# A change to a kernel

A Trainium2 kernel in Tile for eight cores. Each change is traced through the code before it is run; then its result is given, and at the end why.

## The inputs

From the reference program:

~~~python
D_MODEL = 1024
BATCH = 1
SEQ = 512
DEPTH = 1
PLE_DIM = 256
ROPE_THETA = 500000.0
EPS = 1e-6
NEG_INF = -1e30
MIX_WIDTH = D_MODEL
MLA_V_DIM = 64
MLA_NOPE_DIM = 64
MLA_ROPE_DIM = 32
MLA_QK_DIM = MLA_NOPE_DIM + MLA_ROPE_DIM
MLA_WIDTH = MIX_WIDTH // 2
MLA_HEADS = MLA_WIDTH // MLA_V_DIM
MLA_Q_RANK = 3 * D_MODEL // 8
MLA_KV_RANK = 4 * MLA_V_DIM
Q_BLOCK = 128
DIL_HEAD_DIM = 64
DIL_WIDTH = MIX_WIDTH - MLA_WIDTH
DIL_HEADS = DIL_WIDTH // DIL_HEAD_DIM
DIL_ROT_DIM = DIL_HEAD_DIM // 4
DIL_PATTERNS = ((128, 1), (512, 4), (2048, 16))
IN_SPLITS = (MLA_Q_RANK, MLA_KV_RANK, MLA_ROPE_DIM, DIL_WIDTH, DIL_WIDTH, DIL_WIDTH)
IN_WIDTH = sum(IN_SPLITS)
PEER_KEYS = 128
PEER_EXPERTS = PEER_KEYS * PEER_KEYS
PEER_HEADS = 8
PEER_QDIM = 128
PEER_HALF = PEER_QDIM // 2
PEER_TOPK = 16
PEER_CHUNK = 128
kernel_name = "hybrid_mla_dilswa_peer_encoder"
_first_inputs = setup_float32
_narrow_inputs = setup_float32
~~~

The reference program's inputs, by name, type and shape, before any split over the cores:

~~~text
x: bfloat16 [1, 512, 1024]
p: bfloat16 [1, 1, 512, 256]
g_mix: bfloat16 [1, 1024]
w_in: bfloat16 [1, 1024, 2208]
g_cq: bfloat16 [1, 384]
w_uq: bfloat16 [1, 384, 768]
g_ckv: bfloat16 [1, 256]
w_ukv: bfloat16 [1, 256, 1024]
g_out_mla: bfloat16 [1, 512]
g_out_dil: bfloat16 [1, 512]
w_out: bfloat16 [1, 1024, 1024]
g_ffn: bfloat16 [1, 1024]
w_peer_q: bfloat16 [1, 1024, 1024]
peer_keys1: bfloat16 [1, 128, 64]
peer_keys2: bfloat16 [1, 128, 64]
peer_u: bfloat16 [1, 16384, 1024]
peer_v: bfloat16 [1, 16384, 1024]
g_ple: bfloat16 [1, 1024]
w_ple_gate: bfloat16 [1, 1024, 1024]
w_ple_proj: bfloat16 [1, 256, 1024]
g_final: bfloat16 [1024]
~~~

## The kernel

This version passes the check below. Parts that the changes do not touch are left out, as marked.

~~~python
import numpy as np
import ml_dtypes
import concourse.bass as bass
from concourse import mybir
BF = mybir.dt.bfloat16
HF = mybir.dt.float16
F32 = mybir.dt.float32
I32 = mybir.dt.int32
ACT = mybir.ActivationFunctionType
ALU = mybir.AluOpType
AX = mybir.AxisListType
EPS = 1e-6
ALL = ("core_a", "core_b", "hbm")
GROUPS = [list(range(8))]
NEG = -30000.0
def input_shard_spec():
    return {
        "x": (None, ALL, None),
        "w_uq": (None, None, ALL),
        "w_ukv": (None, None, ALL),
        "w_peer_q": (None, None, ALL),
        "peer_u": (None, ALL, None),
        "peer_v": (None, ALL, None),
        "p": (None, None, ALL, None),
    }
def _mult(d):
    d = np.abs(d)
    c = (d <= 64).astype(np.float32)
    c += ((d % 4 == 0) & (d <= 256)).astype(np.float32)
    c += (d % 16 == 0).astype(np.float32)
    return c
def _rope_t(seq, rot):
    inv = 500000.0 ** (-np.arange(0, rot, 2, dtype=np.float32) / rot)
    ang = (np.arange(seq, dtype=np.float32)[:, None] * inv[None, :].astype(np.float32)).T
    c, s = np.cos(ang), np.sin(ang)
    return np.concatenate([c, c], 0), np.concatenate([-s, s], 0)
def kernel(tc, ins, outs):
# ... lines 38 to 41 left out
    def pack(parts):
        cols, offs, o = [], {}, 0
        for nm, a in parts:
            a = np.ascontiguousarray(a).view(np.uint16).reshape(128, -1)
            cols.append(a)
            offs[nm] = (o, o + a.shape[1])
            o += a.shape[1]
        return np.concatenate(cols, 1).view(bf), offs, o
# ... lines 50 to 73 left out
    NCAND = code.size
    sel = (pidx[:, None] % 16 == np.arange(16)[None, :]).astype(bf)
    cc_, offc, ncol = pack([("code", np.tile(code.astype(np.int32), (128, 1))),
# ... lines 77 to 82 left out
    with (tc.sbuf_pool(name="cst", bufs=1) as cp, tc.psum_pool(name="psum", bufs=1) as pp,
          tc.manual_schedule(engines=order)):
        nc.scalar.preload_act_table_set("natural_log_exp_and_others")
        SYNC = mybir.DependencyInfo(mybir.DependencyClass.Sync, mybir.DependencyReason.SCHED_ONLY)
        def ps(shape, dt, tag, name):
            return pp.tile(shape, dt, tag=tag, bufs={"mm": 4, "tr": 2, "u": 2}[tag], name=name)
        uT = cp.tile([128, 16, 8, 128], BF, name="uT")
        vsb = cp.tile([128, 16, 1024], BF, name="vsb")
        wq = cp.tile([128, 8, 128], BF, name="wq")
        wpl = cp.tile([128, 8, 1024], BF, name="wpl")
        cat = cp.tile([128, na], BF, name="cat")
        cct = cp.tile([128, ncol], BF, name="cct")
        gmix = cp.tile([128, 8], F32, name="gmix")
        gcol = cp.tile([128, 37], F32, name="gcol")
        hT = cp.tile([128, 8, 64], F32, name="hT")
        xnT = cp.tile([128, 8, 64], HF, name="xnT")
        pproj = cp.tile([128, 8, 64], F32, name="pproj")
        halves = cp.tile([128, 128], BF, name="halves")
        ones = cp.tile([128, 128], BF, name="ones")
        iotaM = cp.tile([128, 128, 16], BF, name="iotaM")
        iotai = cp.tile([128, 128], I32, name="iotai")
        iotar = cp.tile([128, 16, 16], BF, name="iotar")
        epst = cp.tile([128, 4], F32, name="epst")
        one = cp.tile([128, 1], F32, name="one")
        nc.vector.memset(one[:], 1.0)
        EPSC = {1024: 0, 384: 1, 256: 2, 512: 3}
        for n, c in EPSC.items():
            nc.vector.memset(epst[:, c:c + 1], n * EPS)
        def a_(nm, dt=BF):
            o0, o1 = offa[nm]
            return cat[:, o0:o1].bitcast(dt) if dt != BF else cat[:, o0:o1]
        def c_(nm, dt=BF):
            o0, o1 = offc[nm]
            return cct[:, o0:o1].bitcast(dt) if dt != BF else cct[:, o0:o1]
        def stat_r(dst, parts, n, ssp, nm):
            for i, (lh, a) in enumerate(parts):
                nc.tensor.matmul(ssp, lhsT=lh, rhs=a, start=(i == 0), stop=(i == len(parts) - 1))
            nc.scalar.activation(dst, ssp, ACT.Ln, bias=epst[:, EPSC[n]:EPSC[n] + 1])
            nc.scalar.activation(dst, dst, ACT.Exp, scale=-0.5)
        def bc(ap, k):
            return ap.unsqueeze(1).broadcast_to([128, k, ap.shape[-1]])
        def gb(cols, t):
            return cols.unsqueeze(2).broadcast_to([128, cols.shape[-1], t])
        with tc.sbuf_pool(name="front", bufs=1) as fp:
            xo = fp.tile([64, 1024], BF, name="xo")
            nc.sync.dma_start(out=xo[:], in_=x[0, :, :])
            growa = fp.tile([8, 128], BF, name="growa")
            nc.scalar.dma_start(out=growa[:], in_=ins["g_mix"][0, :].rearrange("(k p) -> k p", p=128))
            growc = fp.tile([5, 128], BF, name="growc")
            for o0, o1, nm in ((0, 3, "g_cq"), (3, 5, "g_ckv")):
                nc.scalar.dma_start(out=growc[o0:o1, :], in_=ins[nm][0, :].rearrange("(k p) -> k p", p=128))
            nc.sync.dma_start(out=cat[:], in_=ca_d[:, :])
            wc = fp.tile([128, 8, 672], BF, name="wc")
# ... lines 136 to 139 left out
            wd = fp.tile([128, 8, 192], BF, name="wd")
# ... lines 141 to 144 left out
            ropeo_t = fp.tile([96, 128], F32, name="ropeo_t")
            nc.scalar.dma_start(out=ropeo_t[64:96, :], in_=ropeo_d[bass.ds(pid, 1), :, :].rearrange("a p c -> (a p) c"))
            grow = fp.tile([32, 128], BF, name="grow")
            G_FFN, G_PLE, G_FIN, G_CQ, G_CKV, G_OUT = 0, 8, 16, 24, 27, 29
            bg = []
            def bload(o, i):
                d = nc.sync.dma_start(out=o, in_=i)
                if len(bg) >= 4:
                    tc.add_manual_dep(d.ins, bg[-4].ins.name, SYNC, reason="few loads in flight")
                bg.append(d)
            def gload(o, nm, p):
                nc.sync.dma_start(out=o, in_=(ins[nm][0, :] if nm != "g_final" else ins[nm][:]).rearrange(
                    "(k p) -> k p", p=p))
            cbt = fp.tile([128, nb], BF, name="cbt")
            dcs = fp.tile([128, 2, 512], HF, name="dcs")
            rms = fp.tile([96, 2, 512], HF, name="rms")
# ... lines 161 to 165 left out
            tbneg = fp.tile([128, nb], BF, name="tbneg")
            bload(tbneg[:], cn_d[:, :])
            wcl.append(bg[-1])
            wuq = fp.tile([128, 3, 96], BF, name="wuq")
            bload(wuq[:], ins["w_uq"][0, :, :].rearrange("(k p) c -> p k c", p=128))
            wcl.append(bg[-1])
            wur = fp.tile([128, 3, 96], BF, name="wur")
            nc.vector.memset(wur[:, :, 0:64], 0.0)
            wukv = fp.tile([128, 2, 128], BF, name="wukv")
            bload(wukv[:], ins["w_ukv"][0, :, :].rearrange("(k p) c -> p k c", p=128))
# ... lines 176 to 178 left out
            gload(grow[0:8, :], "g_ffn", 128)
            gload(grow[8:16, :], "g_ple", 128)
            gload(grow[16:24, :], "g_final", 128)
            wout = fp.tile([128, 8, 1024], BF, name="wout")
            pu, pv = ins["peer_u"], ins["peer_v"]
            def load_u(e):
                bload(vsb[:, e, :], pu[0, 128 * e:128 * e + 128, :])
            load_u(0)
            load_u(1)
            bload(cbt[:], cb_d[:, :])
            load_u(2)
            load_u(3)
            after_c = len(bg)
            for e in range(4, 11):
                load_u(e)
            for hf in range(2):
                for r4 in range(2):
                    b0 = 512 * hf + 256 * r4
                    bload(wout[64 * hf:64 * hf + 64, 4 * r4:4 * r4 + 4, :],
                          ins["w_out"][0, b0:b0 + 256, :].rearrange("(r p) f -> p r f", p=64))
            after_o = len(bg)
            for e in range(11, 16):
                load_u(e)
            kk = cp.tile([128, 128], BF, name="kk")
            bload(kk[:, 0:64], ins["peer_keys1"][0, :, :])
            bload(kk[:, 64:128], ins["peer_keys2"][0, :, :])
            bload(wq[:], ins["w_peer_q"][0, :, :].rearrange("(k p) c -> p k c", p=128))
            po = cp.tile([64, 256], BF, name="po")
            bload(po[:], ins["p"][0, 0, :, :])
            wpr = cp.tile([128, 2, 1024], BF, name="wpr")
            bload(wpr[:], ins["w_ple_proj"][0, :, :].rearrange("(k p) c -> p k c", p=128))
            bload(cct[:], cc_d[:, :])
            bg_o = len(bg)
            identh, ident = a_("identh", HF), a_("ident")
            identf = cp.tile([128, 128], F32, name="identf")
            nc.vector.memset(ones[:], 1.0)
            nc.vector.memset(halves[:], 0.0)
            nc.vector.memset(halves[0:64, 0:64], 1.0)
            nc.vector.memset(halves[64:128, 64:128], 1.0)
            dum = fp.tile([128, 512], BF, name="dum")
            nc.gpsimd.memset(dum[:], 0.0)
            def warm(n, tag="u"):
                w = ps([128, 512], F32, tag, f"warm{len(warmed)}")
                warmed.append(w)
                for _ in range(n):
                    nc.tensor.matmul(w[:], lhsT=ones[:], rhs=dum[:], start=True, stop=True)
            warmed = []
            csend = fp.tile([128, 6, 64], HF, name="csend")
            nc.vector.memset(csend[:, 5, :], 0.0)
            vd = fp.tile([128, 4, 128], HF, name="vd")
            nc.vector.memset(vd[:, :, 0:64], 1.0)
            vm = fp.tile([128, 4, 128], HF, name="vm")
            nc.vector.memset(vm[:, :, 64:128], 1.0)
            gps = ps([128, 8], BF, "u", "gpsa")
            nc.tensor.transpose(gps[:], growa[:], ident[0:8, 0:8])
            nc.vector.tensor_scalar(gmix[:], gps[:], 32.0, None, ALU.mult)
            tp = ps([128, 8, 64], BF, "tr", "tp_xo")
            for k in range(8):
                nc.tensor.transpose(tp[:, k, :], xo[:, 128 * k:128 * k + 128], ident[0:64, 0:64])
            sq = fp.tile([128, 8, 64], BF, tag="sq", bufs=2, name="sq0")
            xraw = fp.tile([128, 8, 64], BF, name="xraw")
            nc.vector.tensor_copy(xraw[:], tp[:])
            nc.vector.tensor_tensor(sq[:], xraw[:], xraw[:], ALU.mult)
            xg = fp.tile([128, 8, 64], F32, tag="xg", bufs=2, name="xg0")
            nc.vector.tensor_tensor(xg[:], xraw[:], gb(gmix[:], 64), ALU.mult)
            r0 = fp.tile([128, 64], F32, name="r0")
            ssp = ps([128, 64], F32, "u", "ss0")
            stat_r(r0[:], [(ones[:], sq[:, k, :]) for k in range(8)], 1024, ssp[:], "0")
            xoT = fp.tile([128, 8, 64], HF, name="xoT")
            X0 = cp.tile([128, 8, 8, 64], HF, name="X0", tag="XT")
            for n in range(2):
                ks = slice(4 * n, 4 * n + 4)
                xodone = nc.vector.tensor_tensor(xoT[:, ks, :], xg[:, ks, :], bc(r0[:], 4), ALU.mult)
                with tc.collective(replica_groups=GROUPS, shared_outs=[X0[:, ks, :, :]], sems=1, stream="xo"[n]) as cc:
                    inc = cc.remote_dma_broadcast_einops(
                        X0[:, ks, :, :], xoT[:, ks, :], remote_sem=cc.sems[0], repeat="R p k f -> S p k R f")
                    cc.wait_inc(cc.sems[0], inc, acquire=[X0[:, ks, :, :]])
            for d in wcl[2:]:
                tc.add_manual_dep(d.ins, xodone.ins.name, SYNC, reason="behind the broadcast of x")
            gpc = ps([128, 37], BF, "u", "gpsc")
            nc.tensor.transpose(gpc[:, 0:5], growc[:], ident[0:5, 0:5])
            warm(10)
            nc.gpsimd.iota(iotaM[:], pattern=[[1, 128], [0, 16]], base=0, channel_multiplier=0,
                           allow_small_or_imprecise_dtypes=True)
            nc.gpsimd.iota(iotai[:], pattern=[[1, 128]], base=0, channel_multiplier=0)
            nc.gpsimd.iota(iotar[:], pattern=[[1, 16], [0, 16]], base=0, channel_multiplier=0,
                           allow_small_or_imprecise_dtypes=True)
            t1 = cbt[:]
            for o0, o1, n in ((24, 27, 384), (27, 29, 256)):
                nc.vector.tensor_scalar(gcol[:, o0:o1], gpc[:, o0 - 24:o1 - 24], float(n) ** 0.5, None, ALU.mult)
            nc.vector.tensor_copy(wur[:, :, 64:80], wuq[:, :, 80:96])
            nc.vector.tensor_copy(wur[:, :, 80:96], wuq[:, :, 64:80])
            osend = fp.tile([128, 512], HF, name="osend")
            class Head:
                pass
            def head(masked, nm):
                hd = Head()
                hd.masked, hd.nm = masked, nm
                hd.PT = fp.tile([128, 4, 4, 128], HF, name="PT" + nm)
                hd.P, hd.d, hd.O = {}, {}, {}
                return hd
            def score(hd, i):
                S = ps([128, 512], F32, "mm", f"S{hd.nm}{i}")
                nc.tensor.matmul(S[:], lhsT=hd.q[:, 128 * i:128 * i + 128], rhs=hd.k[:, :], start=True,
                                 stop=not hd.masked)
                if hd.masked:
                    nc.tensor.matmul(S[:], lhsT=ident, rhs=tbneg[:, 128 * (3 - i):128 * (3 - i) + 512],
                                     start=False, stop=True)
                exps(hd, i, S)
            def exps(hd, i, S):
                m = fp.tile([128, 1], F32, tag="m", name=f"m{hd.nm}{i}", bufs=4)
                nc.vector.tensor_reduce(m[:], S[:], AX.X, ALU.max, negate=True)
                P = fp.tile([128, 512], HF, tag="P", name=f"P{hd.nm}{i}", bufs=4)
                if hd.masked:
                    nc.scalar.activation(P[:], S[:], ACT.Exp, bias=m[:])
                else:
                    d = fp.tile([128, 1], F32, tag="d", name=f"d{hd.nm}{i}", bufs=4)
                    nc.scalar.activation(P[:], S[:], ACT.Exp, bias=m[:], accum_out=d[:])
                    hd.d[i] = d
                hd.P[i] = P
            def scale(hd, i):
                d, P = hd.d[i], hd.P[i]
                nc.vector.reciprocal(d[:], d[:])
                nc.vector.tensor_scalar(P[:], P[:], d[:], None, ALU.mult)
            def turn(hd, i):
                pt = ps([128, 4, 128], HF, "tr", f"pt{hd.nm}{i}")
                for kt in range(4):
                    nc.tensor.transpose(pt[:, 3 - kt, :], hd.P[i][:, 128 * kt:128 * kt + 128], identh)
                if hd.masked:
                    nc.vector.tensor_tensor(
                        hd.PT[:, :, i, :], pt[:],
                        t1[:, 128 * i:128 * i + 512].rearrange("p (a b) -> p a b", a=4), ALU.mult)
                elif i % 2 == 0:
                    nc.scalar.copy(hd.PT[:, :, i, :], pt[:])
                else:
                    nc.vector.tensor_copy(hd.PT[:, :, i, :], pt[:])
            def gather(hd, i):
                if i % 2 == 0:
                    hd.O[i // 2] = ps([128, 2, 128], F32, "u", f"O{hd.nm}{i}")
                for kt in range(4):
                    nc.tensor.matmul(hd.O[i // 2][:, i % 2, :], lhsT=hd.v[:, kt, :], rhs=hd.PT[:, 3 - kt, i, :],
                                     start=(kt == 0), stop=(kt == 3))
            def denom(hd, osl, dsl):
                hd.rec = fp.tile([128, 2, 256], F32, name="rec" + hd.nm, tag="r" + hd.nm)
                for n in range(2):
                    nc.scalar.activation(hd.rec[osl, n, :].rearrange("p (a b) -> p a b", a=2), hd.O[n][dsl, :, :], ACT.Ln)
                nc.scalar.activation(hd.rec[osl, :, :], hd.rec[osl, :, :], ACT.Exp, scale=-1.0)
            def settle(hd, osl):
                for n in range(2):
                    nc.vector.tensor_tensor(
                        osend[osl, 256 * n:256 * n + 256].rearrange("p (a b) -> p a b", a=2), hd.O[n][osl, :, :],
                        hd.rec[osl, n, :].rearrange("p (a b) -> p a b", a=2), ALU.mult)
            def turn_u(e, act=False):
                tpu = ps([128, 8, 128], BF, "u", f"tpu{e}")
                for k in range(8):
                    nc.tensor.transpose(tpu[:, k, :], vsb[:, e, 128 * k:128 * k + 128], ident)
                if act:
                    nc.scalar.copy(uT[:, e, :, :], tpu[:])
                else:
                    nc.vector.tensor_scalar(uT[:, e, :, :].bitcast(I32), tpu[:].bitcast(I32), 0, None, ALU.bitwise_or)
            D, M = head(True, "d"), head(False, "m")
            D.v, M.v = vd, vm
            qkp = ps([128, 512], F32, "mm", "qkp")
            for k in range(8):
                nc.tensor.matmul(qkp[:], lhsT=wd[:, k, 0:128], rhs=X0[:, k, :, :].rearrange("p a b -> p (a b)"),
                                 start=(k == 0), stop=(k == 7))
            qks = fp.tile([128, 512], HF, name="qks")
            nc.scalar.copy(qks[:], qkp[:])
            vps = ps([128, 4, 64], F32, "mm", "vdps")
            def vproj(i):
                for k in range(8):
                    nc.tensor.matmul(vps[:, i, :], lhsT=X0[:, k, 2 * i:2 * i + 2, :].rearrange("p a b -> p (a b)"),
                                     rhs=wd[:, k, 128:192], start=(k == 0), stop=(k == 7))
            vproj(0)
            qkr = ps([128, 512], F32, "mm", "qkr")
            nc.tensor.matmul(qkr[:], lhsT=a_("pd", HF), rhs=qks[:], start=True, stop=True)
            ra = fp.tile([128, 512], HF, tag="ra", name="ra_d")
            rb = fp.tile([128, 512], HF, tag="rb", name="rb_d")
            nc.vector.tensor_tensor(ra[:], qks[:], dcs[:, 0, :], ALU.mult)
            nc.vector.tensor_tensor(rb[:], qkr[:], dcs[:, 1, :], ALU.mult)
            D.q = fp.tile([64, 512], HF, name="qdT")
            D.k = fp.tile([64, 512], HF, name="kdT")
            nc.vector.tensor_tensor(D.k[:], ra[64:128, :], rb[64:128, :], ALU.add)
            nc.vector.tensor_tensor(D.q[:], ra[0:64, :], rb[0:64, :], ALU.add)
            ct = ps([128, 6, 64], F32, "mm", "ct")
            for c in (5, 0, 1, 2, 3, 4):
                for k in range(8):
                    if c < 5:
                        nc.tensor.matmul(ct[:, c, :], lhsT=wc[:, k, 128 * c:128 * c + 128], rhs=xoT[:, k, :],
                                         start=(k == 0), stop=(k == 7))
                    else:
                        nc.tensor.matmul(ct[0:96, c, :], lhsT=wc[:, k, 576:672], rhs=xoT[:, k, :],
                                         start=(k == 0), stop=(k == 7))
            def mla_qk():
                qmp = ps([96, 512], F32, "mm", "qmp")
                qmr = ps([96, 512], F32, "mm", "qmr")
                for w, o in ((wuq, qmp), (wur, qmr)):
                    for k in range(3):
                        nc.tensor.matmul(o[:], lhsT=w[:, k, :], rhs=C[:, k, :, :].rearrange("p a b -> p (a b)"),
                                         start=(k == 0), stop=(k == 2))
                M.q = fp.tile([96, 512], HF, name="qmT")
                M.k = fp.tile([96, 512], HF, name="kmT")
                ram = fp.tile([128, 512], HF, name="ra_m", tag="rm")
                rbm = fp.tile([128, 512], HF, name="rb_m", tag="rmb")
                nc.vector.tensor_tensor(ram[64:96, :], qmp[64:96, :], rms[64:96, 0, :], ALU.mult)
                nc.scalar.mul(M.q[0:64, :], qmp[0:64, :], 96.0 ** -0.5)
                nc.vector.tensor_tensor(rbm[64:96, :], qmr[64:96, :], rms[64:96, 1, :], ALU.mult)
                kps = ps([64, 512], F32, "mm", "kps")
                for k in range(2):
                    nc.tensor.matmul(kps[:], lhsT=wukv[:, k, 0:64],
                                     rhs=C[:, 3 + k, :, :].rearrange("p a b -> p (a b)"), start=(k == 0), stop=(k == 1))
                nc.vector.tensor_tensor(M.q[64:96, :], ram[64:96, :], rbm[64:96, :], ALU.add)
                nc.scalar.copy(M.k[0:64, :], kps[:])
                nc.vector.tensor_copy(M.k[64:96, :].rearrange("p (a b) -> p a b", a=8), C[64:96, 5, :, :])
            def mla_v():
                vpm = ps([128, 4, 64], F32, "tr", "vmps")
                for i in range(4):
                    for k in range(2):
                        nc.tensor.matmul(vpm[:, i, :],
                                         lhsT=C[:, 3 + k, 2 * i:2 * i + 2, :].rearrange("p a b -> p (a b)"),
                                         rhs=wukv[:, k, 64:128], start=(k == 0), stop=(k == 1))
                nc.scalar.copy(vm[:, :, 0:64], vpm[:])
            sqc = fp.tile([128, 5, 64], BF, name="sqc")
            nc.scalar.activation(sqc[:], ct[:, 0:5, :], ACT.Square)
            krs = fp.tile([96, 64], HF, name="krs")
            nc.scalar.copy(krs[64:96, :], ct[64:96, 5, :])
            lo, hi = slice(0, 64), slice(64, 128)
            cg = fp.tile([128, 8, 64], F32, tag="xg", bufs=2, name="cg")
            nc.vector.tensor_tensor(cg[:, 0:5, :], ct[:, 0:5, :], gb(gcol[:, G_CQ:G_CQ + 5], 64), ALU.mult)
            vproj(1)
            rc = fp.tile([128, 2, 64], F32, name="rc")
# ... lines 410 to 412 left out
                    nc.tensor.matmul(ssc[:, i, :], lhsT=ones[:], rhs=sqc[:, k, :], start=(k == ks[0]), stop=(k == ks[-1]))
            for i, n in ((0, 384), (1, 256)):
                nc.scalar.activation(rc[:, i, :], ssc[:, i, :], ACT.Ln, bias=epst[:, EPSC[n]:EPSC[n] + 1])
            nc.scalar.activation(rc[:], rc[:], ACT.Exp, scale=-0.5)
            krp = ps([96, 64], F32, "tr", "krp")
            pmh = a_("pm", HF)
            nc.tensor.matmul(krp[:], lhsT=pmh[64:96, :], rhs=krs[64:96, :], start=True, stop=True)
            kra = fp.tile([96, 128], F32, name="kra")
            nc.vector.tensor_tensor(kra[64:96, 0:64], krs[64:96, :], ropeo_t[64:96, 0:64], ALU.mult)
            nc.vector.tensor_tensor(kra[64:96, 64:128], krp[64:96, :], ropeo_t[64:96, 64:128], ALU.mult)
            C = fp.tile([128, 6, 8, 64], HF, name="C")
            def send_c(ks, st):
                with tc.collective(replica_groups=GROUPS, shared_outs=[C[:, ks, :, :]], sems=1, stream=st) as cc:
                    inc = cc.remote_dma_broadcast_einops(
                        C[:, ks, :, :], csend[:, ks, :], remote_sem=cc.sems[0], repeat="R p k f -> S p k R f")
                    cc.wait_inc(cc.sems[0], inc, acquire=[C[:, ks, :, :]])
            nc.vector.tensor_tensor(csend[:, 0:3, :], cg[:, 0:3, :], bc(rc[:, 0, :], 3), ALU.mult)
            send_c(slice(0, 3), "c")
            nc.vector.tensor_tensor(csend[64:96, 5, :], kra[64:96, 0:64], kra[64:96, 64:128], ALU.add)
            csdone = nc.vector.tensor_tensor(csend[:, 3:5, :], cg[:, 3:5, :], bc(rc[:, 1, :], 2), ALU.mult)
            send_c(slice(3, 6), "e")
            for d in bg[after_c:after_o]:
                tc.add_manual_dep(d.ins, csdone.ins.name, SYNC, reason="behind the broadcast of c")
            score(D, 0)
            vproj(2)
            vproj(3)
            nc.scalar.copy(vd[:, :, 64:128], vps[:])
            score(D, 1)
            score(D, 2)
            turn(D, 0)
            score(D, 3)
            turn(D, 1)
            turn_u(0)
            turn(D, 2)
            turn_u(1, True)
            gather(D, 0)
            turn(D, 3)
            gather(D, 1)
            mla_qk()
            gather(D, 2)
            gather(D, 3)
            score(M, 0)
            score(M, 1)
            denom(D, hi, lo)
            score(M, 2)
            scale(M, 0)
            score(M, 3)
            mla_v()
            warm(1, "mm")
            scale(M, 1)
            turn(M, 0)
            warm(2, "mm")
            scale(M, 2)
            turn(M, 1)
            scale(M, 3)
            settle(D, hi)
            gather(M, 0)
            turn(M, 2)
            gather(M, 1)
            warm(1, "mm")
            turn(M, 3)
            gather(M, 2)
            nc.scalar.copy(osend[0:64, 0:256], M.O[0][0:64, :, :].rearrange("p a b -> p (a b)"))
            gather(M, 3)
            osdone = nc.vector.tensor_copy(osend[0:64, 256:512], M.O[1][0:64, :, :].rearrange("p a b -> p (a b)"))
            for d in bg[after_o:bg_o]:
                tc.add_manual_dep(d.ins, osdone.ins.name, SYNC, reason="behind the exchange of o")
            orecv = fp.tile([128, 8, 64], HF, name="orecv")
            with tc.collective(replica_groups=GROUPS, shared_outs=[orecv[:]], sems=1, stream="o") as cc:
                inc = cc.remote_dma_broadcast_einops(
                    orecv[:], osend[:].rearrange("p (s f) -> p s f", s=8), remote_sem=cc.sems[0],
                    rearrange="R p S f -> S p R f")
                cc.wait_inc(cc.sems[0], inc, acquire=[orecv[:]])
            gps2 = ps([128, 32], BF, "u", "gpsb")
            nc.tensor.transpose(gps2[:], grow[:], ident[0:32, 0:32])
            for o0, o1, p0, n in ((0, 24, 0, 1024), (29, 37, 24, 512)):
                nc.vector.tensor_scalar(gcol[:, o0:o1], gps2[:, p0:p0 + o1 - o0], float(n) ** 0.5, None, ALU.mult)
            nc.gpsimd.tensor_copy(identf[:], ident)
            turn_u(2)
            turn_u(3, True)
            warm(3)
            sqo = fp.tile([128, 8, 64], BF, tag="sq", bufs=2, name="sqo")
            nc.vector.tensor_tensor(sqo[:], orecv[:], orecv[:], ALU.mult)
            og = fp.tile([128, 8, 64], F32, tag="xg", bufs=2, name="og")
            nc.vector.tensor_tensor(og[:], orecv[:], gb(gcol[:, G_OUT:G_OUT + 8], 64), ALU.mult)
            ro = fp.tile([128, 64], F32, name="ro")
            sso = ps([128, 64], F32, "tr", "sso")
            stat_r(ro[:], [(halves[:], sqo[:, k, :]) for k in range(8)], 512, sso[:], "o")
            mx = fp.tile([128, 8, 64], HF, name="mx")
            for n in range(2):
                ks = slice(4 * n, 4 * n + 4)
                nc.vector.tensor_tensor(mx[:, ks, :], og[:, ks, :], bc(ro[:], 4), ALU.mult)
            turn_u(4, True)
            turn_u(5)
            turn_u(6, True)
            sqh = fp.tile([128, 8, 64], BF, tag="sq", bufs=2, name="sqh")
            hg = fp.tile([128, 8, 64], F32, tag="xg", bufs=2, name="hg")
            ssh = ps([128, 64], F32, "tr", "ssh")
            for n in range(2):
                ch = slice(4 * n, 4 * n + 4)
                hp = ps([128, 4, 64], F32, "mm", f"hp{n}")
                for c in range(4):
                    d0 = 128 * (4 * n + c)
                    for r in range(8):
                        nc.tensor.matmul(hp[:, c, :], lhsT=wout[:, r, d0:d0 + 128], rhs=mx[:, r, :],
                                         start=(r == 0), stop=(r == 7))
                nc.vector.tensor_tensor(hT[:, ch, :], hp[:], xraw[:, ch, :], ALU.add)
                nc.scalar.activation(sqh[:, ch, :], hT[:, ch, :], ACT.Square)
                nc.vector.tensor_tensor(hg[:, ch, :], hT[:, ch, :], gb(gcol[:, G_FFN + 4 * n:G_FFN + 4 * n + 4], 64),
                                        ALU.mult)
            rh = fp.tile([128, 64], F32, name="rh")
            stat_r(rh[:], [(ones[:], sqh[:, k, :]) for k in range(8)], 1024, ssh[:], "h")
            XT = cp.tile([128, 8, 8, 64], HF, name="XT", tag="XT")
            with tc.collective(replica_groups=GROUPS, shared_outs=[XT[:]], sems=2, stream="x") as cc:
                incs = []
                for n in range(2):
                    ks = slice(4 * n, 4 * n + 4)
                    nc.vector.tensor_tensor(xnT[:, ks, :], hg[:, ks, :], bc(rh[:], 4), ALU.mult)
                    incs.append(cc.remote_dma_broadcast_einops(
                        XT[:, :, ks, :], xnT[:, ks, :], remote_sem=cc.sems[n], repeat="R p k f -> S p R k f"))
                for n in range(2):
                    cc.wait_inc(cc.sems[n], incs[n], acquire=[XT[:, :, 4 * n:4 * n + 4, :]])
        with tc.sbuf_pool(name="peer", bufs=1, reuse_waits="tile") as qp:
            A = qp.tile([128, 16, 4, 8, 16], BF, name="A", tag="A")
            aps = {}
            def first(e, ks=range(8)):
                if ks[0] == 0:
                    aps[e] = ps([128, 512], F32, "mm", f"ap{e}")
                ap = aps[e]
                for k in ks:
                    nc.tensor.matmul(ap[:], lhsT=uT[:, e, k, :], rhs=XT[:, :, k, :], start=(k == 0), stop=(k == 7))
                if ks[-1] < 7:
                    return
                nc.scalar.activation(A[:, e, :, :, :].rearrange("p j r t -> p r j t"),
                                     ap[:].rearrange("p (r j t) -> p r j t", r=8, j=4), ACT.Gelu)
            Grs, oh = {}, {}
            pix = qp.tile([128, 3, 64], BF, name="pix")
            Grt = [qp.tile([128, 8, 16, 16], BF, name=f"Gr{j}") for j in range(4)]
            yrt = {j: qp.tile([128, 1024], BF, name=f"yr{j}", tag="yr", bufs=2) for j in range(2)}
            def open_buffers():
                nc.vector.memset(pix[:, 0, 0:1], 0.0)
                for j in range(4):
                    nc.vector.memset(Grt[j][:, 0, 0, 0:1], 0.0)
                for j in range(2):
                    nc.vector.memset(yrt[j][:, 0:1], 0.0)
            def onehot(j):
                o1 = qp.tile([128, 128, 16], BF, tag="o1", name=f"o1_{j}", bufs=2)
                o2 = qp.tile([128, 128, 16], BF, tag="o2", name=f"o2_{j}", bufs=2)
                def pb(s):
                    return pix[:, s, 16 * j:16 * j + 16].unsqueeze(1).broadcast_to([128, 128, 16])
                nc.vector.tensor_tensor(o2[:], iotaM[:], pb(1), ALU.is_equal)
                nc.vector.tensor_tensor(o1[:], iotaM[:], pb(0), ALU.is_equal)
                nc.vector.tensor_tensor(o1[:], o1[:], pb(2), ALU.mult)
                oh[j] = (o1, o2)
            def gates(j):
                o1, o2 = oh[j]
                Gs = qp.tile([128, 128, 16], BF, tag="Gs", name=f"Gs{j}", bufs=2)
                for t4 in range(4):
                    gp = ps([128, 4, 128], F32, ("tr", "u")[t4 % 2], f"gp{j}{t4}")
                    for t in range(4):
                        nc.tensor.matmul(gp[:, t, :], lhsT=o2[:, :, 4 * t4 + t], rhs=o1[:, :, 4 * t4 + t],
                                         start=True, stop=True)
                    nc.scalar.copy(Gs[:, :, 4 * t4:4 * t4 + 4].rearrange("p i t -> p t i"), gp[:])
                Gr = Grt[j]
# ... lines 577 to 582 left out
            def weigh(j):
                for e2 in range(2):
                    es = slice(8 * e2, 8 * e2 + 8)
                    nc.vector.tensor_tensor(A[:, es, j, :, :], A[:, es, j, :, :],
                                            Grs[j][:, :, es, :].rearrange("p r e t -> p e r t"), ALU.mult)
            yrs = {}
            ybs = {}
            def second(j, n):
                if n == 0:
                    ybs[j] = qp.tile([128, 1024], BF, tag="yb", name=f"yb{j}", bufs=2)
                yb = ybs[j]
                yp = ps([128, 512], F32, "mm", f"yp{j}{n}")
                for e in range(16):
                    nc.tensor.matmul(yp[:], lhsT=A[:, e, j, :, :].rearrange("p r t -> p (r t)"),
                                     rhs=vsb[:, e, 512 * n:512 * n + 512], start=(e == 0), stop=(e == 15))
                nc.scalar.copy(yb[:, 512 * n:512 * n + 512], yp[:])
                if n == 0:
                    return
                yr = yrt[j] if j < 2 else qp.tile([128, 1024], BF, name=f"yr{j}", tag="yr", bufs=2)
                with tc.collective(replica_groups=GROUPS, shared_outs=[yr[:]], sems=1, stream=f"y{j % 2}") as cc:
                    inc = cc.remote_dma_broadcast_einops(
                        yr[:], yb[:], remote_sem=cc.sems[0], rearrange="R (S a) f -> S (R a) f")
                    cc.wait_inc(cc.sems[0], inc, acquire=[yr[:]])
                yrs[j] = yr
            sqy = qp.tile([128, 8, 64], BF, name="sqy")
            hgy = qp.tile([128, 8, 64], BF, name="hgy")
            ry = qp.tile([128, 64], F32, name="ry")
            def collect(j):
                js = slice(16 * j, 16 * j + 16)
                yr = yrs[j]
                yt = ps([128, 8, 16], F32, "u", f"yt{j}")
                for c in range(8):
                    nc.tensor.matmul(yt[:, c, :], lhsT=yr[:, 128 * c:128 * c + 128], rhs=c_("sel"), start=True, stop=True)
                nc.vector.tensor_tensor(hT[:, :, js], yt[:], hT[:, :, js], ALU.add)
                nc.vector.tensor_tensor(sqy[:, :, js], hT[:, :, js], hT[:, :, js], ALU.mult)
                nc.vector.tensor_tensor(hgy[:, :, js], hT[:, :, js], gb(gcol[:, G_PLE:G_PLE + 8], 16), ALU.mult)
            def finish_(j):
                js = slice(16 * j, 16 * j + 16)
                ssy = ps([128, 16], F32, "u", f"ssy{j}")
                stat_r(ry[:, js], [(ones[:], sqy[:, k, js]) for k in range(8)], 1024, ssy[:], f"y{j}")
            tp = ps([128, 2, 64], BF, "tr", "tp_p")
            for k in range(2):
                nc.tensor.transpose(tp[:, k, :], po[:, 128 * k:128 * k + 128], ident[0:64, 0:64])
            pT = cp.tile([128, 2, 64], BF, name="pT")
            nc.vector.tensor_copy(pT[:], tp[:])
            for e in range(7, 13):
                turn_u(e, e % 3 == 2)
                if e == 9:
                    open_buffers()
            kblk = qp.tile([128, 256], BF, name="kblk")
            nc.vector.memset(kblk[:], 0.0)
            tpkk = ps([128, 128], BF, "u", "tpkk")
            nc.tensor.transpose(tpkk[:], kk[:], ident)
            nc.vector.tensor_copy(kblk[0:64, 0:128], tpkk[0:64, :])
            nc.vector.tensor_copy(kblk[64:128, 128:256], tpkk[64:128, :])
            qps = ps([128, 512], F32, "mm", "qps")
            for ks in (range(4), range(4, 8)):
                for k in ks:
                    q_last = nc.tensor.matmul(qps[:], lhsT=wq[:, k, :], rhs=XT[:, :, k, :], start=(k == 0), stop=(k == 7))
                if ks[0] == 0:
                    q_first = q_last
                    turn_u(13)
                    first(0, ks)
                    turn_u(14, True)
                    turn_u(15)
                    pj = ps([128, 8, 64], F32, "tr", "pj")
                    for c in range(8):
                        for k in range(2):
                            nc.tensor.matmul(pj[:, c, :], lhsT=wpr[:, k, 128 * c:128 * c + 128], rhs=pT[:, k, :],
                                             start=(k == 0), stop=(k == 1))
                    nc.scalar.preload_act_table_set("gelu_and_others")
                    nc.scalar.mul(pproj[:], pj[:], 0.5)
                    first_late = len(bg)
                    for e in range(0, 16, 2):
                        bload(vsb[:, e:e + 2, :], pv[0, 128 * e:128 * e + 256, :].rearrange("(e p) d -> p e d", p=128))
                    for q in range(4):
                        bload(wpl[:, 2 * q:2 * q + 2, :],
                              ins["w_ple_gate"][0, 256 * q:256 * q + 256, :].rearrange("(k p) c -> p k c", p=128))
                    for d in bg[first_late:]:
                        tc.add_manual_dep(d.ins, q_first.ins.name, SYNC, reason="behind the broadcast of h")
            qsb = qp.tile([128, 512], HF, name="qsb")
            nc.vector.tensor_copy(qsb[:], qps[:])
            first(0, range(4, 8))
            senc = qp.tile([128, 4, 256], F32, name="senc")
            for b2 in range(2):
                sps = ps([128, 2, 256], F32, "tr", f"sps{b2}")
                for bb in range(2):
                    b = 2 * b2 + bb
                    nc.tensor.matmul(sps[:, bb, :], lhsT=qsb[:, 128 * b:128 * b + 128], rhs=kblk[:],
                                     start=True, stop=True)
                nc.vector.scalar_tensor_tensor(
                    senc[:, 2 * b2:2 * b2 + 2, :].bitcast(I32).rearrange("p b (s k) -> p (b s) k", s=2),
# ... lines 675 to 678 left out
            vv = qp.tile([128, 4, 2, 16], F32, name="vv")
            for b in range(4):
                for s in range(2):
                    src = senc[:, b, 128 * s:128 * s + 128]
                    t2 = qp.tile([128, 128], F32, tag="t2", name=f"t2_{b}{s}", bufs=2)
# ... lines 684 to 686 left out
            idi = qp.tile([128, 2, 4, 16], I32, name="idi")
            idb = qp.tile([128, 2, 4, 16], BF, name="idb")
# ... lines 689 to 691 left out
            idr = qp.tile([128, 8, 16, 16], BF, name="idr", tag="Gs", bufs=2)
            nc.scalar.copy(idr[:].rearrange("p a r k -> p (a r) k"),
                           idb[:].rearrange("p s b r -> p (s b r)").unsqueeze(2).broadcast_to([128, 128, 16]))
            cand = qp.tile([128, 4, NCAND], F32, name="cand")
# ... lines 696 to 705 left out
            tops = qp.tile([128, 4, 16], F32, name="tops")
            for b in range(4):
                t3 = qp.tile([128, NCAND], F32, tag="t3", name=f"t3_{b}", bufs=2)
# ... lines 709 to 711 left out
            ge = qp.tile([128, 4, 16], F32, name="ge")
            nc.vector.tensor_tensor(ge[:], tops[:], tops[:, :, 0:1].broadcast_to([128, 4, 16]), ALU.subtract)
            rki = qp.tile([128, 2, 64], I32, name="rki")
            rkb = qp.tile([128, 2, 64], BF, name="rkb")
# ... lines 716 to 719 left out
            eq = qp.tile([128, 8, 16, 16], BF, name="eq", tag="Gs", bufs=2)
# ... lines 721 to 724 left out
            val = qp.tile([128, 3, 64], BF, name="val")
# ... lines 726 to 730 left out
            gs = qp.tile([128, 4], F32, name="gs")
# ... lines 732 to 742 left out
            vsend = qp.tile([16, 8, 3, 64], BF, name="vsend")
# ... lines 744 to 785 left out
            gt = qp.tile([128, 8, 64], F32, name="gt", tag="senc")
            sqf = qp.tile([128, 8, 64], BF, name="sqf")
            hgf = qp.tile([128, 8, 64], F32, name="hgf", tag="hgy2")
            gps_ = []
            for n in range(2):
                gp2 = ps([128, 4, 64], F32, "mm", f"gate{n}")
                gps_.append(gp2)
                for c in range(4):
# ... lines 794 to 811 left out
            rf = qp.tile([64, 1], F32, name="rf")
            ssf = ps([64, 1], F32, "u", "ssf")
            tpo = [ps([64, 512], F32, "mm", f"tpo{n}") for n in range(2)]
            for n in range(2):
                for c in range(4):
# ... lines 817 to 821 left out
            ofs = qp.tile([64, 2, 8, 512], BF, name="ofs", tag="A")
            for n in range(2):
                of = qp.tile([64, 512], BF, name=f"of{n}")
                if n == 0:
                    nc.vector.tensor_scalar(of[:], tpo[n][:], rf[:], None, ALU.mult)
                else:
                    nc.scalar.activation(of[:], tpo[n][:], ACT.Copy, scale=rf[:])
                ofull = ofs[:, n, :, :]
# ... lines 830 to 836 left out
~~~

## The check

Each version is built for the chip and then run in the instruction-level simulator with its race detector on. The run must end, and the outputs must be finite and agree with the reference within bounds. A version can fail by a data race, a semaphore race, a deadlock, NaN or inf, wrong values, a read of memory that it has not written, or a refusal by the build. The simulator fills memory that was never written with NaN and refuses most reads of bytes that still belong to an earlier tile. Tile gives a tile its slot at its first write; tiles of one tag take their slots in the order in which the code first writes them, while other ready work may be reordered; a deadlock over slots is found when the kernel is built. The race detector takes semaphore waits and drains, with what follows from them, as order. Queue order serves between TensorE's matmuls and transposes, except in the row-tile case below; on another engine it does not order a compute instruction's write after an earlier compute instruction's read, whatever the distance. It also counts as data races, when nothing orders them, two engines on one PSUM bank and 32-partition quadrant, reads included; two matmuls from different row tiles of one tiling mode into one bank and quadrant; and two Pool instructions in which different Q7 cores both read or both write the same 16 partitions, the cores being counted from each operand's start partition. A wait on an engine's compute instruction covers its earlier compute instructions. Most reads of SBUF or PSUM bytes last written under another tensor's name are refused, padding included.

## Change 1, to the kernel above

~~~diff
--- before.py
+++ after.py
@@ -257,7 +257,7 @@
                 tc.add_manual_dep(d.ins, xodone.ins.name, SYNC, reason="behind the broadcast of x")
             gpc = ps([128, 37], BF, "u", "gpsc")
             nc.tensor.transpose(gpc[:, 0:5], growc[:], ident[0:5, 0:5])
-            warm(10)
+            warm(7)
             nc.gpsimd.iota(iotaM[:], pattern=[[1, 128], [0, 16]], base=0, channel_multiplier=0,
                            allow_small_or_imprecise_dtypes=True)
             nc.gpsimd.iota(iotai[:], pattern=[[1, 128]], base=0, channel_multiplier=0)
@@ -266,8 +266,6 @@
             t1 = cbt[:]
             for o0, o1, n in ((24, 27, 384), (27, 29, 256)):
                 nc.vector.tensor_scalar(gcol[:, o0:o1], gpc[:, o0 - 24:o1 - 24], float(n) ** 0.5, None, ALU.mult)
-            nc.vector.tensor_copy(wur[:, :, 64:80], wuq[:, :, 80:96])
-            nc.vector.tensor_copy(wur[:, :, 80:96], wuq[:, :, 64:80])
             osend = fp.tile([128, 512], HF, name="osend")
             class Head:
                 pass
@@ -308,13 +306,13 @@
                     nc.vector.tensor_tensor(
                         hd.PT[:, :, i, :], pt[:],
                         t1[:, 128 * i:128 * i + 512].rearrange("p (a b) -> p a b", a=4), ALU.mult)
-                elif i % 2 == 0:
+                elif i < 3:
                     nc.scalar.copy(hd.PT[:, :, i, :], pt[:])
                 else:
                     nc.vector.tensor_copy(hd.PT[:, :, i, :], pt[:])
             def gather(hd, i):
                 if i % 2 == 0:
-                    hd.O[i // 2] = ps([128, 2, 128], F32, "u", f"O{hd.nm}{i}")
+                    hd.O[i // 2] = ps([128, 2, 128], F32, "u" if hd.masked else "mm", f"O{hd.nm}{i}")
                 for kt in range(4):
                     nc.tensor.matmul(hd.O[i // 2][:, i % 2, :], lhsT=hd.v[:, kt, :], rhs=hd.PT[:, 3 - kt, i, :],
                                      start=(kt == 0), stop=(kt == 3))
@@ -360,6 +358,8 @@
             D.k = fp.tile([64, 512], HF, name="kdT")
             nc.vector.tensor_tensor(D.k[:], ra[64:128, :], rb[64:128, :], ALU.add)
             nc.vector.tensor_tensor(D.q[:], ra[0:64, :], rb[0:64, :], ALU.add)
+            nc.vector.tensor_copy(wur[:, :, 64:80], wuq[:, :, 80:96])
+            nc.vector.tensor_copy(wur[:, :, 80:96], wuq[:, :, 64:80])
             ct = ps([128, 6, 64], F32, "mm", "ct")
             for c in (5, 0, 1, 2, 3, 4):
                 for k in range(8):
@@ -449,28 +449,27 @@
             turn(D, 3)
             gather(D, 1)
             mla_qk()
+            mla_v()
             gather(D, 2)
             gather(D, 3)
+            denom(D, hi, lo)
             score(M, 0)
             score(M, 1)
-            denom(D, hi, lo)
             score(M, 2)
             scale(M, 0)
             score(M, 3)
-            mla_v()
-            warm(1, "mm")
+            warm(2, "mm")
             scale(M, 1)
             turn(M, 0)
-            warm(2, "mm")
+            warm(1, "mm")
             scale(M, 2)
             turn(M, 1)
             scale(M, 3)
             settle(D, hi)
+            turn(M, 2)
             gather(M, 0)
-            turn(M, 2)
+            turn(M, 3)
             gather(M, 1)
-            warm(1, "mm")
-            turn(M, 3)
             gather(M, 2)
             nc.scalar.copy(osend[0:64, 0:256], M.O[0][0:64, :, :].rearrange("p a b -> p (a b)"))
             gather(M, 3)
@@ -488,9 +487,8 @@
             for o0, o1, p0, n in ((0, 24, 0, 1024), (29, 37, 24, 512)):
                 nc.vector.tensor_scalar(gcol[:, o0:o1], gps2[:, p0:p0 + o1 - o0], float(n) ** 0.5, None, ALU.mult)
             nc.gpsimd.tensor_copy(identf[:], ident)
-            turn_u(2)
-            turn_u(3, True)
-            warm(3)
+            warm(2, "mm")
+            turn_u(2, True)
             sqo = fp.tile([128, 8, 64], BF, tag="sq", bufs=2, name="sqo")
             nc.vector.tensor_tensor(sqo[:], orecv[:], orecv[:], ALU.mult)
             og = fp.tile([128, 8, 64], F32, tag="xg", bufs=2, name="og")
@@ -502,9 +500,9 @@
             for n in range(2):
                 ks = slice(4 * n, 4 * n + 4)
                 nc.vector.tensor_tensor(mx[:, ks, :], og[:, ks, :], bc(ro[:], 4), ALU.mult)
+            turn_u(3)
             turn_u(4, True)
             turn_u(5)
-            turn_u(6, True)
             sqh = fp.tile([128, 8, 64], BF, tag="sq", bufs=2, name="sqh")
             hg = fp.tile([128, 8, 64], F32, tag="xg", bufs=2, name="hg")
             ssh = ps([128, 64], F32, "tr", "ssh")
@@ -625,8 +623,9 @@
                 nc.tensor.transpose(tp[:, k, :], po[:, 128 * k:128 * k + 128], ident[0:64, 0:64])
             pT = cp.tile([128, 2, 64], BF, name="pT")
             nc.vector.tensor_copy(pT[:], tp[:])
-            for e in range(7, 13):
-                turn_u(e, e % 3 == 2)
+            for e in range(6, 13):
+                turn_u(e, e % 5 in (2, 4))
+                warm(1, "mm")
                 if e == 9:
                     open_buffers()
             kblk = qp.tile([128, 256], BF, name="kblk")
~~~

### Trace

1. The diff, hunk by hunk.
 - `warm(10)` becomes `warm(7)`: one "u" PSUM tile, fewer matmuls.
 - The two `wur` copies move from before `class Head` to after the `D.q` add, on VectorE.
 - `turn`: the unmasked copy goes to ScalarE for i = 0, 1, 2 and to VectorE for i = 3.
 - `gather`: the M output tiles move from tag "u" to "mm".
 - The M sequence: `mla_v()` and `denom` move up, warms are redistributed, and `turn(M, 2)` and `turn(M, 3)` move ahead of gathers.
 - After the exchange of o: `turn_u(2)`, `turn_u(3, True)`, `warm(3)` become `warm(2, "mm")`, `turn_u(2, True)`.
 - After `mx`: 4, 5, 6 become 3, 4, 5.
 - In the peer block: `range(6, 13)`, another engine choice, and `warm(1, "mm")` in each trip.

2. `warm(7)` still writes with `start=True, stop=True` and nobody reads the tile. The tile name comes from `len(warmed)`, so names stay unique. Closed.

3. Do the moved `wur` copies still precede their reader? The reader is `mla_qk`, which uses `for w, o in ((wuq, qmp), (wur, qmr))` and is called after `gather(D, 1)`. The copies write columns 64:80 and 80:96, and the memset wrote 0:64, so all 96 columns are written first. The `wuq` load may wait on `xodone`, an earlier VectorE instruction, so the copies do not wait on anything behind themselves. Lines 176 to 178 are left out. On the printed lines this closes.

4. Is ScalarE legal for the `turn` copy? It reads fp16 from PSUM and writes fp16 to SBUF. The Trainium skill's PSUM page allows ScalarE reads of any dtype. Each copy writes `hd.PT[:, :, i, :]`, and its reader is `gather(M, i)`, traced later for i = 0 to 3. Closed.

5. Can the "mm" ring, 4 slots, deadlock? First writes run qkp, vdps, qkr, ct, Sd0 to Sd3, qmp, qmr, kps, Sm0 to Sm3, warm, warm, Om0, Om2, warm, hp0, hp1. At Sm0 the previous four are Sd3, qmp, qmr, kps, and Sm0 takes over Sd3's place at the latest; exps of D 3 reads it early. Sm3 needs at most kps gone, whose reader is the scalar copy into `M.k`, before score. Om0 comes when Sm2, Sm3 and two unread warms are the previous four; `exps` reads the S tiles ahead of `turn(M, 2)`. Om2 needs one more of these. The next warm follows the two osend copies in the code. hp0 and hp1 find Om0 or Om2 read by those copies. No instruction waits on a later one of its own queue.

6. The "u" ring, 2 slots: tpu0, tpu1, Od0, Od2, gpsb, tpu2. Od0 waits for the copy of tpu0 and Od2 for that of tpu1, both traced earlier. gpsb waits for Od0, read by `denom` and `settle`. Removing Om0 and Om2 shortens this ring. Closed.

7. The "tr" ring: ptd0, ptd1, ptd2, ptd3, vmps, ptm0 to ptm3. The order is the same as before the move, because `mla_v` followed `turn(D, 3)` in both. vmps needs ptd2's VectorE multiply, traced earlier. ptm2 needs ptm0's scalar copy, issued after the M exps, which do not wait on ptm2. ptm3 needs ptm1's scalar copy likewise. Closed.

8. Does `mla_v` early read unready data? It reads `C[:, 3 + k, ...]`, acquired in `send_c(slice(3, 6), "e")`, and `wukv`, whose load stands earlier; `mla_qk` reads both as well. It writes `vm[:, :, 0:64]` before `gather(M, 0)`. Closed.

9. `denom(D, hi, lo)` reads both `hd.O[n]`, written by gathers 0 to 3, all ahead. It writes `rec` on the hi rows, read by `settle(D, hi)`. Does it block ScalarE? It waits only on PE work already queued before score(M, 0). Closed.

10. M accumulation: `gather(M, 0)` completes four matmuls, then `gather(M, 1)` opens a group in the other columns of the same bank. The skill's PSUM page says `first_mm` clears bits and not data, so the finished columns stay. The osend copy of O[0] runs while `gather(M, 3)` writes O[1], a different bank. Closed.

11. Coverage of `uT`: 0, 1, then 2, then 3, 4, 5, then 6 to 12, then 13, 14, 15. All sixteen are written once. `turn_u(6)` reads `vsb[:, 6, :]`, and the `pv` loads that overwrite `vsb` come after `turn_u(15)` in the code. Engine choice is 7, 9, 12 on ScalarE; the vector path bitcasts whole words. Closed.

12. Who owns the bytes read by `warm(1, "mm")` in the peer block? It runs `nc.tensor.matmul(w[:], lhsT=ones[:], rhs=dum[:], ...)`. `ones` is `cp.tile`, which lives to the end. `dum` is `dum = fp.tile([128, 512], BF, name="dum")`, from `with tc.sbuf_pool(name="front", bufs=1) as fp:`. That block ends after the `XT` collective, and the loop stands inside `with tc.sbuf_pool(name="peer", ..., reuse_waits="tile") as qp:`. The earlier warms all stand inside the front block. So trips e = 6, 7, ..., 12 each read a tile whose pool has closed.

13. What would the bytes hold? The printed front tiles before `dum`, xo 2048, wc 10752, wd 3072, wout 16384 and the smaller ones, put it about 42 KiB in if packed in order. At e = 9 `open_buffers` makes the first writes to pix (384 bytes), four Grt of 4096 and two yr of 2048 bytes, about 20 KiB, or about 36 KiB with A below. An overwrite during the loop is thus not shown by the printed sizes; `senc` is a likelier taker, after the loop.

14. Does any other new peer access use `fp`? `po`, `ident`, `kk`, `wq` and `identf` come from `cp`. The warm tiles themselves sit in "mm", four slots, unread, so qps and ap0 get theirs. Only `dum` crosses.

15. Weighing: the rings, moved copies and reordered gathers close. The remaining fault is the use of `dum` after its pool has been released, in all seven trips whatever the schedule. It would be met first while the kernel is built, as an access to a released tile. A stale read or a slot cycle is the less likely form, and a pass remains possible if the release is placed behind these late accesses and the bytes stay untouched. The forecast is a refusal by the build.

Verdict before the run: the build refuses it (chance of passing: 33 in 100).

### Result

The version deadlocked.

~~~text
concourse.bass_interp.DeadlockException: Deadlock detected!
Tile tpu12_898 (needed by I-899, InstMatmult from kernel.py::332) is waiting for a slot of tag 'u' of pool 'psum' (bufs=2); all of that tag's slots are held by tpu10_874, tpu11_886.
If the tiles on a line above must be live at the same time, raise bufs= for their tag or give some of them another tag.
Core 0, ins I-799, BassTilePoolBoundary (release boundary of pool front) from kernel.py::126 deadlocked waiting for instruction I-909, InstMatmult from kernel.py::224 to complete in instruction I-799
Core 0, ins I-799, BassTilePoolBoundary (release boundary of pool front) from kernel.py::126 deadlocked waiting for instruction I-1830, BassTileRelease from test.py::541 to start in instruction I-799
Core 0, ins I-800, BassTilePoolBoundary (alloc boundary of pool peer) from kernel.py::533 deadlocked waiting for instruction I-799, BassTilePoolBoundary (release boundary of pool front) from kernel.py::126 to start in instruction I-800
Core 0, ins I-867, InstMemset from kernel.py::551 deadlocked waiting for instruction I-800, BassTilePoolBoundary (alloc boundary of pool peer) from kernel.py::533 to complete in instruction I-867
Core 0, ins I-868, InstMemset from kernel.py::553 deadlocked waiting for instruction I-800, BassTilePoolBoundary (alloc boundary of pool peer) from kernel.py::533 to complete in instruction I-868
Core 0, ins I-868, InstMemset from kernel.py::553 deadlocked waiting for instruction I-867, InstMemset from kernel.py::551 to start in instruction I-868
Core 0, ins I-869, InstMemset from kernel.py::553 deadlocked waiting for instruction I-800, BassTilePoolBoundary (alloc boundary of pool peer) from kernel.py::533 to complete in instruction I-869
Core 0, ins I-869, InstMemset from kernel.py::553 deadlocked waiting for instruction I-868, InstMemset from kernel.py::553 to start in instruction I-869
[cut]
~~~

## Trying a fix

Step 12 found it. I-799, the release of front, waits for I-909, warm's last matmul; tpu12 holds that up, because the VectorE copies of tpu10 and tpu11 queue behind memsets I-867 and I-868, which need I-800. The late warms need data outside front; iotaM costs no space.

~~~diff
--- before.py
+++ after.py
@@ -218,9 +218,9 @@
             dum = fp.tile([128, 512], BF, name="dum")
             nc.gpsimd.memset(dum[:], 0.0)
-            def warm(n, tag="u"):
+            def warm(n, tag="u", rhs=None):
                 w = ps([128, 512], F32, tag, f"warm{len(warmed)}")
                 warmed.append(w)
                 for _ in range(n):
-                    nc.tensor.matmul(w[:], lhsT=ones[:], rhs=dum[:], start=True, stop=True)
+                    nc.tensor.matmul(w[:], lhsT=ones[:], rhs=dum[:] if rhs is None else rhs, start=True, stop=True)
             warmed = []
             csend = fp.tile([128, 6, 64], HF, name="csend")
@@ -626,5 +626,5 @@
             for e in range(6, 13):
                 turn_u(e, e % 5 in (2, 4))
-                warm(1, "mm")
+                warm(1, "mm", iotaM[:, 0:32, :].rearrange("p a b -> p (a b)"))
                 if e == 9:
                     open_buffers()
~~~

The seven late warms then read only `ones` and `iotaM`, both in cst, so the release of front no longer waits for a matmul behind tpu12. The slice is 32 * 16 = 512 finite bf16 columns, written once by Pool before the peer block and only read afterwards. SBUF does not grow, and the mm ring is unchanged. A fault that the build-time deadlock hid, in the reordered M sequence or in left-out lines, remains possible, but the traced rings close. Chance of passing: 88 in 100.

The patched version passed the check.

The run confirms that the release of front no longer has to wait for the loop's warms, and that the reordered M sequence holds in the simulator; the patched version was not run on a chip. The patch cures the fault and gives up nothing of the change: all seven late warms stay, with `iotaM` as moving data. The earlier warms stand inside the front block and may keep `dum`, so the printed lines show no other place to mend.

## Why change 1 failed

The release of a pool waits for every access to its tiles, also for those written in the code after its `with` block has closed. The first writes into the next pool that reuses its bytes wait for that release. The message bears this out with its release boundary and alloc boundary.

An access to a closed pool's tile therefore deadlocks when it is queued behind anything that needs those first writes. Before the change all warms stood inside the front block, so the release waited for nothing in the loop.

The build stops while the instructions are being ordered, so no program exists and nothing reaches a chip.

The trace in hindsight. Step 12 found the right line and the right tile: "trips e = 6, 7, ..., 12 each read a tile whose pool has closed." Step 15 then assumed without checking that this is "an access to a released tile" refused by the build, and ranked "a slot cycle" below it. The release instead waits for the late readers.

No step followed that wait. Step 14 looked at the "mm" slots only, and step 6 stopped the "u" ring at tpu2. Carried on to the loop, it would have met `if e == 9: open_buffers()`, and behind it two VectorE trips in a row, 10 and 11, on a tag with two slots.

Step 13's byte count was beside the point: the message shows the alloc boundary of peer waiting for the release boundary of front, and the memsets waiting for the alloc boundary, and the deadlock needs no overwrite of `dum`. Step 5's "No instruction waits on a later one of its own queue" served for the "mm" ring it counted, but not for the loop. Step 15's "the rings, moved copies and reordered gathers close" claimed too much for the same reason: the "u" ring does not close in the loop. With the late reads moved off `dum`, the patched version passes with the moved copies and reordered gathers as they were.

To carry over. When an added instruction reads a tile of a pool whose `with` block has closed, take that pool's release to wait for the read, and check whether the read is queued behind anything that needs the next pool's first writes, PSUM slots included.
